# A change to a kernel

A Trainium2 kernel in raw Bass for eight cores. Each change is traced through the code before it is run; then its result is given, and at the end why.

## The inputs

From the reference program:

~~~python
D_MODEL = 1024
BATCH = 1
SEQ = 1024
DEPTH = 2
CONV_WIDTH = 5
NORM_EPS = 1e-5
SSD_HEADS = 16
SSD_HEAD_DIM = 64
SSD_INNER = SSD_HEADS * SSD_HEAD_DIM
SSD_STATE = 128
SSD_GROUPS = 2
SSD_CHUNK = 128
SSD_CONV_CH = SSD_INNER + 2 * SSD_GROUPS * SSD_STATE
GDN_HEADS = 8
GDN_HEAD_DIM = 128
GDN_INNER = GDN_HEADS * GDN_HEAD_DIM
GDN_CHUNK = 64
GDN_CONV_CH = 3 * GDN_INNER
EVEN_SPLITS = (SSD_INNER, SSD_CONV_CH, 2 * SSD_HEADS, GDN_CONV_CH, GDN_INNER, 2 * GDN_HEADS, 2 * GDN_HEADS)
EVEN_IN_COLS = sum(EVEN_SPLITS)
EVEN_MIX_WIDTH = SSD_INNER + GDN_INNER
ATTN_HEADS = 16
ATTN_KV_HEADS = 4
ATTN_REP = ATTN_HEADS // ATTN_KV_HEADS
ATTN_HEAD_DIM = 64
ATTN_WINDOW = 128
ATTN_BLOCK = ATTN_WINDOW
ATTN_SPLITS = (ATTN_HEADS * ATTN_HEAD_DIM, ATTN_KV_HEADS * ATTN_HEAD_DIM, ATTN_KV_HEADS * ATTN_HEAD_DIM)
ATTN_IN_COLS = sum(ATTN_SPLITS)
D_FF = 4 * D_MODEL
N_EVEN = (DEPTH + 1) // 2
N_ODD = DEPTH // 2
DEEPNORM_ALPHA = (2 * DEPTH) ** 0.25
~~~

The reference program's inputs, by name, type and shape, before any split over the cores:

~~~text
x: float32 [1, 1024, 1024]
even_w_in: float32 [1, 1024, 6720]
ssd_conv_w: float32 [1, 5, 1536]
ssd_conv_b: float32 [1, 1536]
ssd_dt_bias: float32 [1, 2, 16]
ssd_a_log: float32 [1, 2, 16]
ssd_d: float32 [1, 16]
ssd_norm_w: float32 [1, 1024]
gdn_conv_w: float32 [1, 5, 3072]
gdn_dt_bias: float32 [1, 2, 8]
gdn_a_log: float32 [1, 2, 8]
gdn_norm_w: float32 [1, 128]
even_w_out: float32 [1, 2048, 1024]
attn_w_qkv: float32 [1, 1024, 1536]
attn_sink: float32 [1, 16]
attn_w_o: float32 [1, 1024, 1024]
ln_mix_g: float32 [2, 1024]
ln_mix_b: float32 [2, 1024]
mlp_w1: float32 [2, 1024, 4096]
mlp_w2: float32 [2, 4096, 1024]
ln_ffn_g: float32 [2, 1024]
ln_ffn_b: float32 [2, 1024]
~~~

## The kernel

This version passes the check below. Parts that the changes do not touch are left out, as marked.

~~~python
from contextlib import ExitStack
import concourse.bass as bass
import concourse.mybir as mybir
import numpy as np
F32 = mybir.dt.float32
F32R = mybir.dt.float32r
ALU = mybir.AluOpType
ACT = mybir.ActivationFunctionType
AX = mybir.AxisListType.X
CORES = 8
P = 128
S = 1024
D = 1024
# ... lines 14 to 16 left out
WIN = NW * P
KT = D // P
HALF = 512
CONV = 5
PAD = CONV // 2
EPS = 1e-5
ALPHA = 4 ** 0.25
SSD_H, SSD_HD, SSD_G, SSD_N = 16, 64, 2, 128
# ... lines 25 to 35 left out
SLAB = 256
RING = 2
# ... lines 38 to 46 left out
BLK = P + 2 * PAD
WCOLS = WIN + 2 * PAD
TOK = WCOLS + NO * BLK
F_TAKE, F_KEEP, F_LAST, F_OWN, FLAGS = 0, NO, 2 * NO, 2 * NO + 1, 2 * NO + 1 + NW
ATTN_HEADS, ATTN_KV, ATTN_HD = 16, 4, 64
FF = 4 * D
# ... lines 53 to 58 left out
    def sb(self, name, shape, dt=F32):
        return self.ctx.enter_context(self.nc.sbuf_tensor(f"{self.name}_{name}", shape, dt))
    def sem(self, name):
        self.sems.append(self.nc.alloc_semaphore(name=f"{self.name}_{name}"))
        return self.sems[-1]
# ... lines 64 to 69 left out
def product(pe, out, wh, wl, xh, xl, first=True, last=True):
    pe.matmul(out, wh, xh, start=first, stop=False)
    pe.matmul(out, wh, xl, start=False, stop=False)
    return pe.matmul(out, wl, xh, start=False, stop=last)
def phase_masks(nc, A, mem):
    masks = {"le": (1, -1, 0), "gt": (-1, 1, -1), "ge": (-1, 1, 0), "lt": (1, -1, -1)}
    with ExitStack() as ctx:
# ... lines 77 to 80 left out
        with nc.Block() as block:
            @block.sync
            def _(sp):
# ... lines 84 to 86 left out
            def _(pool):
# ... lines 88 to 98 left out
def token_cols(c):
    first = PAD + c * P if c < NW else WCOLS + (c - NW) * BLK + PAD
    return slice(first, first + P)
class Tile:
    def __init__(self, n, slab, half, name, col, turn):
        self.n, self.slab, self.half, self.name = n, slab, half, name
# ... lines 105 to 117 left out
    def groups(self):
        half = (TOK - WCOLS) // 2
# ... lines 120 to 122 left out
    for slab, (name, col) in enumerate(IN_SLABS):
# ... lines 124 to 127 left out
def phase_in(nc, A, mem):
    ps, ident, flags = mem["ps"], mem["ident"], mem["flags"]
# ... lines 130 to 140 left out
    with ExitStack() as ctx:
        ph = Phase(nc, ctx, "in")
        sb, sem = ph.sb, ph.sem
        xh, xl = sb("xh", [P, KT, TOK], F32R), sb("xl", [P, KT, TOK], F32R)
        raw = sb("raw", [P, RING, KT * SLAB])
        wh, wl = sb("wh", [P, RING, KT * SLAB], F32R), sb("wl", [P, RING, KT * SLAB], F32R)
# ... lines 147 to 164 left out
        s_xl = sem("xl_done")
# ... lines 166 to 174 left out
        s_sum = sem("sum")
# ... lines 176 to 178 left out
        s_wh = sem("wh_done")
# ... lines 180 to 196 left out
        PIECE = KT * SLAB // 4
# ... lines 198 to 217 left out
        with nc.Block() as block:
            @block.sync
            def _(sp):
# ... lines 221 to 247 left out
            def _(pool):
# ... lines 249 to 251 left out
            def _(pe):
                def narrow_products():
                    pe.wait_ge(s_wl, split_count(NARROW_AT))
                    for c in (0, *range(NW, NT)):
# ... lines 256 to 258 left out
                        first = token_cols(c).start
# ... lines 260 to 335 left out
            def _(act):
# ... lines 337 to 343 left out
                def high(j):
# ... lines 345 to 374 left out
                def evacuate(t):
# ... lines 376 to 390 left out
                    ins = act.activation(out[:, 0:WCOLS], ps[:, b, 0:WCOLS], ACT.Copy)
                    if t.full:
                        ins = act.activation(out[:, WCOLS:].rearrange("p (g n) -> p g n", g=2),
# ... lines 394 to 398 left out
                    ins = act.activation(acc[:, 0:WIN], out[:, PAD:PAD + WIN], ACT.Copy, scale=tap)
                    if t.full:
                        ins = act.activation(acc[:, WIN:].rearrange("p (i n) -> p i n", n=P),
# ... lines 402 to 476 left out
            def _(dve):
# ... lines 478 to 484 left out
                def low(j):
# ... lines 486 to 491 left out
                def done(ins):
                    nonlocal n
                    n += 1
                    ins.then_inc(s_nv, 1)
                    dve.wait_ge(s_nv, n)
# ... lines 497 to 521 left out
                def convolve(t):
# ... lines 523 to 530 left out
                    for j in [j for j in range(CONV) if j != PAD]:
                        for v in when:
                            out = acc[:, 0:WIN] if v == 0 else sums[:, v - 1, :]
                            src = buf[:, j:j + WIN] if v == 0 else outside[:, v - 1, j:j + P]
                            if when[v]:
                                dve.wait_ge(s_tap, when[v])
                            ins = dve.scalar_tensor_tensor(out=out, in0=src, scalar=weight(v, j), in1=out, op0=ALU.mult,
# ... lines 538 to 568 left out
def phase_ssd(nc, A, mem):
    ps, flags, y = mem["ps"], mem["flags"], mem["mix"]
    W = SSD_H * SSD_HD
    GW = W // SSD_G
# ... lines 573 to 576 left out
    with ExitStack() as ctx:
        ph = Phase(nc, ctx, "sd")
        sb, sem = ph.sb, ph.sem
# ... lines 580 to 640 left out
        def cols(name, t, d, g=None):
# ... lines 642 to 645 left out
        with nc.Block() as block:
            @block.sync
            def _(sp):
# ... lines 649 to 662 left out
            def _(pool):
# ... lines 664 to 697 left out
            def _(pe):
# ... lines 699 to 797 left out
            def _(act):
# ... lines 799 to 838 left out
            def _(dve):
# ... lines 840 to 936 left out
def phase_gdn(nc, A, mem):
    ps, ident, flags, mix = mem["ps"], mem["ident"], mem["flags"], mem["mix"]
    B = 32
# ... lines 940 to 946 left out
    GRAMS = ((0, 1), (2, 3), (4, 5, 6, 7))
# ... lines 948 to 951 left out
    with ExitStack() as ctx:
        ph = Phase(nc, ctx, "gd")
        sb, sem = ph.sb, ph.sem
# ... lines 955 to 962 left out
        near, far = (mix[:, n, 0:D].rearrange("p (u i) -> p u i", i=P) for n in range(2)), mix[:, 2, 0:D]
        near = tuple(near)
        far = far.rearrange("p (u i) -> p u i", i=P)
        low, inv = sb("low", [P, 2, B, B]), sb("inv", [P, 2, B, B])
# ... lines 967 to 972 left out
        rest = mem["xt1"][:, 2 * NT * P + 256:].rearrange("p (n i) -> p n i", i=P)
# ... lines 974 to 1001 left out
        s_pxt, s_xt = two("pxt"), two("xt_done")
# ... lines 1003 to 1055 left out
        def half(a, at):
# ... lines 1057 to 1067 left out
        with nc.Block() as block:
            @block.sync
            def _(sp):
# ... lines 1071 to 1134 left out
            def _(pool):
# ... lines 1136 to 1154 left out
            def _(pe):
# ... lines 1156 to 1295 left out
            def _(act):
# ... lines 1297 to 1363 left out
                def scan(p):
# ... lines 1365 to 1370 left out
                    def window_values(s, j):
# ... lines 1372 to 1374 left out
                        for d in range(2):
                            t, c = way(j, d), 2 * p + s + d * GDN_H
                            src = ps[:, leave_bank(s), 2 * d * P:(2 * d + 1) * P]
# ... lines 1378 to 1387 left out
            def _(dve):
# ... lines 1389 to 1405 left out
                def prepare(h):
                    r, g, p, s = h % KEEP, h % 2, h // 2, h % 2
                    def masked(m):
# ... lines 1409 to 1413 left out
                        near = [t for t in GRAMS[m] if t < NW]
# ... lines 1415 to 1479 left out
                def scan(p):
# ... lines 1481 to 1487 left out
                    def outside_update(s, i):
# ... lines 1489 to 1494 left out
                        else:
                            dve.wait_ge(s_run[s], NO * p + i)
                            dve.scalar_tensor_tensor(out=run[:, s, :], in0=run[:, s, :],
                                                     scalar=column("etot", NW + i, H0 + 2 * p + s),
                                                     in1=part, op0=ALU.mult, op1=ALU.add).then_inc(s_run[s], 1)
                    def outside_take(s, i):
# ... lines 1501 to 1507 left out
                        else:
                            dve.wait_ge(s_take[s], (NO + 1) * p + i)
                            dve.scalar_tensor_tensor(out=forward, in0=run[:, s, :], scalar=flag, in1=forward, op0=ALU.mult,
                                                     op1=ALU.add).then_inc(s_take[s], 1)
# ... lines 1512 to 1537 left out
                    def window_from_state(s, j):
                        for d in range(2):
                            t = way(j, d)
                            c = 2 * p + s + d * GDN_H
                            out, src = out_tile(s, t), ps[:, enter_bank(s), (2 * d + 1) * P:(2 * d + 2) * P]
                            output_after(s, j, d)
                            if (j, d) in BEFORE:
                                dve.scalar_tensor_tensor(out=out, in0=src, scalar=einq[:, t, c:c + 1], in1=out, op0=ALU.mult,
                                                         op1=ALU.add).then_inc(s_o[s], 1)
                            else:
                                dve.tensor_scalar(out, src, einq[:, t, c:c + 1], None, ALU.mult).then_inc(s_o[s], 1)
                    def window_update(s, j):
                        dve.wait_ge(s_c[s], NW * p + j + 1)
                        if j < NW - 1:
                            for d in range(2):
# ... lines 1553 to 1556 left out
                                dve.scalar_tensor_tensor(out=to, in0=to, scalar=column("etot", way(j, d), c),
                                                         in1=ps[:, leave_bank(s), 2 * d * P:(2 * d + 1) * P], op0=ALU.mult,
                                                         op1=ALU.add).then_inc(s_st[s], 1)
                    def window_output(s, j):
                        for d in range(2):
# ... lines 1562 to 1564 left out
                            dve.scalar_tensor_tensor(out=out, in0=ps[:, leave_bank(s), (2 * d + 1) * P:(2 * d + 2) * P],
                                                     scalar=rn[:, 2 * p + s, NT + t:NT + t + 1], in1=out, op0=ALU.mult,
                                                     op1=ALU.add).then_inc(s_o[s], 1)
# ... lines 1568 to 1574 left out
class LayerNorm:
# ... lines 1576 to 1587 left out
    def add(self, dve, t, residual, product):
        dve.scalar_tensor_tensor(out=self.acc[:, t, :], in0=residual, scalar=ALPHA, in1=product.rearrange("p b n -> p (b n)"),
                                 op0=ALU.mult, op1=ALU.add).then_inc(self.s_sum, 1)
    def moments(self, dve, t):
        dve.wait_ge(self.s_sum, t + 1)
        for half in range(2):
            dve.bn_stats(self.stats[:, t, half, :], self.acc[:, t, half * HALF:(half + 1) * HALF]).then_inc(self.s_sta, 1)
# ... lines 1595 to 1612 left out
    def plus_shift(self, pool, t):
        pool.wait_ge(self.s_gain, t + 1)
        pool.tensor_tensor(self.acc[:, t, :], self.acc[:, t, :], self.shift[:, :], ALU.add).then_inc(self.s_done, 1)
OUT_SLABS = 2 * D // (2 * P)
PAIRS = FF // (2 * P)
def layer0_jobs():
    jobs = [("out", s) for s in range(OUT_SLABS)] + [("w1", 0)]
# ... lines 1620 to 1622 left out
def phase_layer0(nc, A, mem):
    ps, ident, mix, flags = mem["ps"], mem["ident"], mem["mix"], mem["flags"]
    xt1, xown, xown_t = mem["xt1"][:, :].rearrange("p (k t) -> p k t", k=KT), mem["xown"], \
        mem["xown_t"][:, :].rearrange("p (k t) -> p k t", k=KT)
    MK = 2 * D // P
    SIZE = 2 * D
    RAW = 3
    SPLITS = 3
    GROUPS = 4 * NW
    jobs = layer0_jobs()
    with ExitStack() as ctx:
        ph = Phase(nc, ctx, "l0")
        sb, sem = ph.sb, ph.sem
        raw = sb("raw", [P, RAW, SIZE])
        wh, wl = sb("wh", [P, SPLITS, SIZE], F32R), sb("wl", [P, SPLITS, SIZE], F32R)
# ... lines 1638 to 1644 left out
        pos, sqr = (mem[n][:, 0:2 * WIN].rearrange("p (f t) -> p f t", f=2) for n in ("xown_t", "xown"))
        hh, hl = sb("hh", [P, 2, 2, WIN], F32R), sb("hl", [P, 2, 2, WIN], F32R)
# ... lines 1647 to 1650 left out
        s_raw = [sem(f"raw{n}") for n in range(RAW)]
        s_wh = sem("wh_done")
        s_wl = sem("wl_done")
        s_used = sem("used")
# ... lines 1655 to 1665 left out
        s_hi = sem("hi")
        s_lo = sem("lo")
        s_res = sem("res")
        s_par = sem("par")
        s_xturn = sem("xturn")
        s_xhi = sem("xhi")
        s_xlo = sem("xlo")
        s_m1 = sem("m1")
# ... lines 1674 to 1676 left out
        s_hl = sem("hl_done")
# ... lines 1678 to 1685 left out
        def wait_used(eng, n):
            kind, s = jobs[n]
            if kind == "w1":
                eng.wait_ge(s_m1, 2 * s + 2)
            else:
                eng.wait_ge(s_used, sum(k != "w1" for k, _ in jobs[:n + 1]))
        def wait_block(eng, n, t):
            if t < NW - 1:
                eng.wait_ge(s_block, (0 if jobs[n][0] == "out" else NW - 1) + t + 1)
            else:
                wait_used(eng, n)
        def banks(b):
            return ps[:, b:b + 2, :].rearrange("p b (k c) -> p (b k) c", c=P)
        with nc.Block() as block:
            @block.sync
            def _(sp):
                def load(n):
                    kind, s = jobs[n]
                    if n >= RAW:
                        sp.wait_ge(s_wl, n - RAW + 1)
                    sp.dma_start(raw[:, n % RAW], A[{"out": "w_out", "w1": "w1_0", "w2": "w2_0"}[kind]][s]
                                 ).then_inc(s_raw[n % RAW], 16)
                sp.dma_start(gw[:, :], A["gdn_norm_w"].partition_broadcast(P)).then_inc(s_gw, 16)
                load(0)
                for t in range(NW):
                    sp.dma_start(gate[:, t, :], A["scr"][t * P:(t + 1) * P, SCR["gate"]:SCR["gate"] + D]).then_inc(s_gate, 16)
# ... lines 1712 to 1726 left out
                sp.dma_start(mem["w_k"][:, :], A["w_kv"][0][:, 0:L1_SIZE // 2]).then_inc(s_wk, 16)
                sp.wait_ge(s_wk, 16)
            @block.gpsimd
            def _(pool):
                pool.memset(eps[:, :], EPS).then_inc(s_eps, 1)
                def split(n):
                    pool.wait_ge(s_wh, n + 1)
                    pool.tensor_tensor(wl[:, n % SPLITS], raw[:, n % RAW], wh[:, n % SPLITS].bitcast(F32), ALU.subtract
                                       ).then_inc(s_wl, 1)
                def gated(t):
# ... lines 1737 to 1743 left out
                    pool.tensor_tensor(g, g, mix[:, t, D:], ALU.mult).then_inc(s_gated, 1)
# ... lines 1745 to 1762 left out
            def _(pe):
# ... lines 1764 to 1773 left out
                def rows_times(n, first, last, hi, lo):
                    for t in range(NW):
                        for half in range(2):
                            for k in range(2):
                                w = slice(k * D + half * HALF, k * D + (half + 1) * HALF)
                                ins = product(pe, ps[:, 2 * t + half, :], hi(k, t), lo(k, t), wh[:, n % SPLITS, w], wl[:, n % SPLITS, w],
                                              first and k == 0, last and k == 1)
                        if last and t < NW - 1:
                            ins.then_inc(s_block, 1)
                    ins.then_inc(s_used, 1)
# ... lines 1784 to 1788 left out
                def hidden(n, s):
                    pe.wait_ge(s_wl, n + 1)
                    for f in range(2):
                        e = 2 * s + f
                        if s == 0:
                            pe.wait_ge(s_xlo, NW)
                        else:
                            pe.wait_ge(s_pos, e - 1)
                        for k in range(KT):
                            w = slice(k * 2 * P + f * P, k * 2 * P + (f + 1) * P)
                            ins = product(pe, ps[:, 6 + f, 0:WIN], wh[:, n % SPLITS, w], wl[:, n % SPLITS, w], xh[:, k, :], xl[:, k, :],
                                          k == 0, k == KT - 1)
                        ins.then_inc(s_m1, 1)
                def second(n, s):
                    pe.wait_ge(s_wl, n + 1)
                    pe.wait_ge(s_hl, 2 * s + 2)
                    rows_times(n, s == 0, s == PAIRS - 1, lambda k, t: hh[:, s % 2, k, t * P:(t + 1) * P],
                               lambda k, t: hl[:, s % 2, k, t * P:(t + 1) * P])
                for G in range(2 * NW):
                    turn(G)
                for n, (kind, s) in enumerate(jobs):
                    if kind == "out":
# ... lines 1811 to 1814 left out
                        if s == OUT_SLABS - 1:
                            for t in range(NW):
# ... lines 1817 to 1821 left out
                                last.then_inc(s_xturn, 1)
# ... lines 1823 to 1838 left out
            def _(act):
                def square(t):
                    if t >= 1:
                        act.wait_ge(s_osum, t)
                    act.activation(osq[:, :], mix[:, t, D:], ACT.Square).then_inc(s_osq, 1)
# ... lines 1844 to 1847 left out
                def high(G):
                    quarter, t = divmod(G, NW)
                    act.wait_ge(s_turn, G + 1)
                    act.activation(mh[:, 4 * quarter:4 * quarter + 4, t * P:(t + 1) * P],
                                   ps[:, 6 + G % 2, :].rearrange("p (k c) -> p k c", c=P), ACT.Copy).then_inc(s_hi, 1)
                def split(n):
                    if n >= len(jobs):
                        return
                    act.wait_ge(s_raw[n % RAW], 16 * (n // RAW + 1))
                    if n >= SPLITS:
                        wait_used(act, n - SPLITS)
                    act.activation(wh[:, n % SPLITS], raw[:, n % RAW], ACT.Copy).then_inc(s_wh, 1)
# ... lines 1860 to 1880 left out
                for t in range(NW):
                    act.wait_ge(s_xturn, t + 1)
                    act.activation(xh[:, :, t * P:(t + 1) * P], banks(6), ACT.Copy).then_inc(s_xhi, 1)
                def relu(e):
                    act.wait_ge(s_m1, e + 1)
                    if e >= 2:
                        act.wait_ge(s_sqr, e - 1)
                    act.activation(pos[:, e % 2, :], ps[:, 6 + e % 2, 0:WIN], ACT.Relu).then_inc(s_pos, 1)
                def high_hidden(e):
                    s, f = divmod(e, 2)
                    act.wait_ge(s_sqr, e + 1)
                    if s >= 2:
                        wait_used(act, jobs.index(("w2", s - 2)))
                    act.activation(hh[:, s % 2, f, :], sqr[:, f, :], ACT.Copy).then_inc(s_hh, 1)
# ... lines 1895 to 1906 left out
                for t in range(NW):
                    act.wait_ge(s_yturn, t + 1)
                    act.activation(xt1[:, :, t * P:(t + 1) * P], banks(6), ACT.Copy).then_inc(s_yt, 1)
                act.wait_ge(s_oturn, 1)
                act.activation(xown_t[:, :, :], banks(0), ACT.Copy).then_inc(s_ot, 1)
# ... lines 1912 to 1914 left out
            def _(dve):
                def low(G):
                    quarter, t = divmod(G, NW)
                    out = (slice(None), slice(4 * quarter, 4 * quarter + 4), slice(t * P, (t + 1) * P))
                    dve.wait_ge(s_hi, G + 1)
                    dve.tensor_tensor(ml[out], ps[:, 6 + G % 2, :].rearrange("p (k c) -> p k c", c=P),
                                      mh[out].bitcast(F32), ALU.subtract).then_inc(s_lo, 1)
                for G in range(2 * NW):
                    low(G)
                for t in range(NW):
                    dve.wait_ge(s_osq, t + 1)
                    dve.tensor_reduce(sums[:, t, :], by_head(osq[:, :]), AX, ALU.add).then_inc(s_osum, 1)
# ... lines 1927 to 1929 left out
                for t in range(NW):
                    dve.wait_ge(s_rec, t + 1)
                    dve.wait_ge(s_gated, 2 * t + 2)
                    dve.tensor_tensor(by_head(mix[:, t, D:]), by_head(gate[:, t, :]),
                                      rec[:, t, :].unsqueeze(2).broadcast_to([P, GDN_H, GDN_D]), ALU.mult).then_inc(s_rows, 1)
                for G in range(2 * NW, GROUPS):
                    low(G)
                dve.wait_ge(s_res, 16)
                dve.wait_ge(s_par, 32)
                for t in range(NW):
                    wait_block(dve, OUT_SLABS - 1, t)
                    ln1.add(dve, t, res[:, t, :], ps[:, 2 * t:2 * t + 2, :])
# ... lines 1942 to 1946 left out
                for t in range(NW):
                    out = (slice(None), slice(None), slice(t * P, (t + 1) * P))
                    dve.wait_ge(s_xhi, t + 1)
                    dve.tensor_tensor(xl[out], banks(6), xh[out].bitcast(F32), ALU.subtract).then_inc(s_xlo, 1)
                def low_hidden(e):
                    s, f = divmod(e, 2)
                    dve.wait_ge(s_hh, e + 1)
                    dve.tensor_tensor(hl[:, s % 2, f, :], sqr[:, f, :], hh[:, s % 2, f, :].bitcast(F32), ALU.subtract
                                      ).then_inc(s_hl, 1)
                for e in range(2 * PAIRS):
                    f = e % 2
                    dve.wait_ge(s_pos, e + 1)
                    if e >= 2:
                        dve.wait_ge(s_hl, e - 1)
                    dve.tensor_tensor(sqr[:, f, :], pos[:, f, :], pos[:, f, :], ALU.mult).then_inc(s_sqr, 1)
                    if e >= 1:
                        low_hidden(e - 1)
                low_hidden(2 * PAIRS - 1)
                dve.wait_ge(s_par, 64)
                dve.wait_ge(ln1.s_done, NW)
                for t in range(NW):
                    wait_block(dve, len(jobs) - 1, t)
                    ln2.add(dve, t, acc[:, t, :], ps[:, 2 * t:2 * t + 2, :])
# ... lines 1970 to 1974 left out
                for t in range(NW):
# ... lines 1976 to 1979 left out
                    else:
                        dve.wait_ge(s_own, t)
                        dve.scalar_tensor_tensor(out=xown[:, :], in0=acc[:, t, :], scalar=own, in1=xown[:, :], op0=ALU.mult,
                                                 op1=ALU.add).then_inc(s_own, 1)
                dve.wait_ge(s_own, NW)
L1_SIZE = 4 * D
L1_PARTS = FF // HALF
def layer1_jobs():
    jobs = [("kv", 0), ("q", 0), ("q", 1), ("o", 0), ("o", 1), ("w1", 0)]
# ... lines 1989 to 1994 stand in the diff
        mem["xown_t"][:, :].rearrange("p (k t) -> p k t", k=KT)
    HEADS, KV, HD = ATTN_HEADS, ATTN_KV, ATTN_HD
# ... lines 1997 to 2028 stand in the diff
        s_rel = sem("rel")
        s_near = sem("near_done")
        s_proj = sem("proj")
        s_in = sem("in")
        s_s = sem("s")
        s_bias = sem("bias")
        s_max = sem("max")
        s_exp = sem("exp")
# ... lines 2037 to 2040 left out
        s_o = sem("o")
        s_row = sem("row_done")
        s_aturn = sem("aturn")
        s_at = sem("at_done")
        s_xturn = sem("xturn")
        s_xt = sem("xt_done")
        s_m1 = sem("m1")
        s_pos = sem("pos_done")
        s_h = sem("h_done")
# ... lines 2050 to 2084 stand in the diff
            @block.gpsimd
            def _(pool):
                pool.memset(eps[:, :], EPS).then_inc(s_eps, 1)
                pool.iota(near[:, :], pattern=[[-1, WIN]], base=0, channel_multiplier=1,
# ... lines 2089 to 2115 stand in the diff
                    if g == 0:
                        pe.wait_ge(s_in, 6)
                    else:
                        pe.wait_ge(s_in, 7)
                        pe.wait_ge(s_bias, REP * g)
                    half = slice((g % 2) * HD, (g % 2 + 1) * HD)
                    for r in range(REP):
                        last = pe.matmul(ps[:, r, 0:WIN], qt[half, 4 * (g // 2) + r, :], kt[half, g // 2, :],
                                         start=True, stop=True)
                    last.then_inc(s_s, 1)
                def turn(g):
                    pe.wait_ge(s_exp, REP * (g + 1))
                    for b in range(NW):
# ... lines 2129 to 2131 left out
                        for r in range(REP):
                            last = pe.transpose(ps[:, 4 + c % 2, r * P:(r + 1) * P], prob[:, g % 2, r, b * P:(b + 1) * P],
# ... lines 2134 to 2146 left out
                queries(1)
                for g in range(KV):
                    if g + 1 < KV:
                        scores(g + 1)
                    turn(g)
                    values(g)
                for half in range(2):
                    pe.wait_ge(s_row, 2 * half + 2)
                    for k in range(4):
# ... lines 2156 to 2208 stand in the diff
                    act.wait_ge(s_proj, f + 1)
                    act.activation(kt[:, f, :], ps[:, f, 0:WIN], ACT.Copy).then_inc(s_in, 1)
                for t in range(NW):
                    act.wait_ge(s_proj, 3 + t)
                    act.activation(vt[:, t, :], ps[:, 2 + t, 0:GW], ACT.Copy).then_inc(s_in, 1)
                for s in range(2):
                    act.wait_ge(s_proj, 6 + s)
                    act.activation(qt[:, 4 * s:4 * s + 4, :], ps[:, 5 + s, :].rearrange("p (j q) -> p j q", j=4), ACT.Copy,
                                   scale=HD ** -0.5).then_inc(s_in, 1)
                def exponentials(g):
                    act.wait_ge(s_max, 4 * g + 3)
                    for r in range(REP):
                        act.activation(prob[:, g % 2, r, :], prob[:, g % 2, r, :], ACT.Exp, bias=ntop[:, g, r:r + 1],
                                       accum_out=den[:, g, r:r + 1]).then_inc(s_exp, 1)
                    act.wait_ge(s_max, 4 * g + 4)
                    act.activation(esink[:, g], lift[:, g], ACT.Exp).then_inc(s_es, 1)
                def turned_out(g):
                    for b in range(NW):
                        c = g * NW + b
                        act.wait_ge(s_pt, c + 1)
# ... lines 2229 to 2262 stand in the diff
            def _(dve):
                n = 0
                def done(ins):
                    nonlocal n
                    n += 1
                    ins.then_inc(s_near, 1)
                    dve.wait_ge(s_near, n)
                done(dve.tensor_scalar(shift[:, 0:1], flags[:, F_OWN + 1:F_OWN + 2], float(P), None, ALU.mult))
                done(dve.tensor_scalar(shift[:, 1:2], flags[:, F_OWN + 2:F_OWN + 3], float(2 * P), None, ALU.mult))
# ... lines 2272 to 2281 stand in the diff
                    dve.wait_ge(s_s, g + 1)
                    if g >= 2:
                        dve.wait_ge(s_pt, NW * (g - 1))
                    for r in range(REP):
                        k = g * REP + r
                        dve.scalar_tensor_tensor(out=prob[:, g % 2, r, :], in0=near[:, :], scalar=slope[:, k:k + 1],
                                                 in1=ps[:, r, 0:WIN], op0=ALU.mult, op1=ALU.add).then_inc(s_bias, 1)
                    dve.wait_ge(s_bias, REP * (g + 1))
                    dve.tensor_reduce(top[:, g], prob[:, g % 2], AX, ALU.max).then_inc(s_max, 1)
# ... lines 2291 to 2294 left out
                    dve.tensor_tensor(lift[:, g], sink[:, heads], top[:, g], ALU.subtract).then_inc(s_max, 1)
                def output(g):
                    dve.wait_ge(s_es, g + 1)
                    dve.wait_ge(s_exp, REP * (g + 1))
                    dve.tensor_tensor(rec[:, g], den[:, g], esink[:, g], ALU.add).then_inc(s_den, 1)
                    dve.wait_ge(s_den, 2 * g + 1)
                    dve.reciprocal(rec[:, g], rec[:, g]).then_inc(s_den, 1)
                    dve.wait_ge(s_den, 2 * g + 2)
                    dve.wait_ge(s_o, g + 1)
                    dve.tensor_tensor(ao[:, g * GW:(g + 1) * GW].rearrange("p (r d) -> p r d", r=REP),
                                      ps[:, 6, 0:GW].rearrange("p (r d) -> p r d", r=REP),
                                      rec[:, g].unsqueeze(2).broadcast_to([P, REP, HD]), ALU.mult).then_inc(s_row, 1)
                softmax(0)
                for g in range(KV):
# ... lines 2309 to 2327 stand in the diff
                ln2.scale(dve, 0)
                ln2.times_gain(dve, 0)
                ln2.plus_shift(dve, 0)
def build(nc, A, out):
    Phase.used = []
    with ExitStack() as ctx:
        s_out = nc.alloc_semaphore(name="out_stored")
        mem = {"s_out": s_out, "ps": ctx.enter_context(nc.psum_tensor("ps", [P, 8, HALF], F32))}
# ... lines 2336 to 2340 left out
        for name, shape in (("scr", (S, SCR_COLS)), ("scr_t", (2 * SSD_G * P, WIN)),
                            ("kt", (GDN_H * P, S)), ("qt", (GDN_H * P, WIN)), ("ys", (P, NW, D)), ("fall", (GDN_H, (NT + NW) * P))):
            A[name] = nc.dram_tensor(name, shape, F32, kind="Internal").ap()
        for name, shape in (("xt1", [P, KT * WIN]), ("xown", [P, D]), ("xown_t", [P, KT * P])):
            keep(ctx, name, shape)
        with ExitStack() as part:
# ... lines 2347 to 2353 left out
            keep(part, "mix", [P, NW, 2 * D])
            phase_ssd(nc, A, mem)
            phase_gdn(nc, A, mem)
            keep(part, "w_k", [P, L1_SIZE // 2])
            phase_layer0(nc, A, mem)
            phase_layer1(nc, A, mem, out)
def layout(c, a):
    first = min(max(c - 1, 0), NT - NW)
    x = a["x"][0]
    padded = np.concatenate([np.zeros((PAD, D), x.dtype), x, np.zeros((PAD, D), x.dtype)])
    outside = [(b, 0) for b in range(first)] + [(b, 1) for b in range(NT - 1, first + NW - 1, -1)]
    rows = [padded[first * P:first * P + WCOLS]]
# ... lines 2366 to 2369 left out
    def cols(name, direction):
        n = SSD_H if name == "dt" else GDN_H
        return w[:, :, COL[name] + direction * n:COL[name] + (direction + 1) * n]
    narrow = [cols(n, d) for n in ("dt", "a", "b") for d in range(2)]
    narrow += [cols(n, d) for b, d in outside for n in ("dt", "a", "b")]
# ... lines 2375 to 2382 left out
    if first > 0:
        flags[F_TAKE + first - 1] = 1
    for i in range(NO):
        flags[F_KEEP + i] = i != first
    flags[F_LAST] = first < NO
    flags[F_OWN + c - first] = 1
    return {
        "xt": np.concatenate(rows).T, "xw": x[first * P:first * P + WIN], "flags": flags,
# ... lines 2391 to 2394 left out
def shared(a):
# ... lines 2396 to 2399 left out
    def rows(m, tiles):
        return m.reshape(-1, tiles, P, D).transpose(0, 2, 1, 3).reshape(-1, P, tiles * D)
# ... lines 2402 to 2432 left out
~~~

## The check

Each version is built for the chip and then run in the instruction-level simulator with its race detector on. The run must end, and the outputs must be finite and agree with the reference within bounds. A version can fail by a data race, a semaphore race, a deadlock, NaN or inf, wrong values, a read of memory that it has not written, or a refusal by the build. The simulator fills memory that was never written with NaN and refuses most reads of bytes that still belong to an earlier tile.

## Change 1, to the kernel above

~~~diff
--- before.py
+++ after.py
@@ -1989,6 +1989,8 @@
     for s in range(1, L1_PARTS):
         jobs += [("w1", s), ("w2", s - 1)]
     return jobs + [("w2", L1_PARTS - 1)]
+def layer1_pieces():
+    return [(kind, s, half) for kind, s in layer1_jobs() for half in range(2) if (kind, half) != ("kv", 0)]
 def phase_layer1(nc, A, mem, out):
     ps, ident, flags = mem["ps"], mem["ident"], mem["flags"]
     xt1, xown, xown_t = mem["xt1"][:, :].rearrange("p (k t) -> p k t", k=KT), mem["xown"], \
@@ -1997,32 +1999,46 @@
     REP = HEADS // KV
     GW = REP * HD
     FAR = -1e30
-    RW = 6
+    PIECE = L1_SIZE // 2
+    RAW, SPLITS = 7, 4
     jobs = layer1_jobs()
+    pieces = layer1_pieces()
+    WHOLE = sum(kind in ("kv", "q") for kind, _, _ in pieces)
+    BY_POOL = (0, 1, 2, 3, 4, 5, 7) + tuple(range(9, len(pieces) - WHOLE, 4))
     with ExitStack() as ctx:
         ph = Phase(nc, ctx, "l1")
         sb, sem = ph.sb, ph.sem
-        w = sb("w", [P, RW, L1_SIZE])
+        w = sb("w", [P, RAW - 1, PIECE])
+        wh, wl = sb("wh", [P, SPLITS, PIECE], F32R), sb("wl", [P, SPLITS, PIECE], F32R)
         kt, qt = sb("kt", [P, 2, WIN]), sb("qt", [P, HEADS // 2, P])
         vt = sb("vt", [P, NW, GW])
-        near, away, far = sb("near", [P, WIN]), sb("away", [P, WIN]), sb("far", [P, WIN])
+        near = sb("near", [P, WIN])
         shift = sb("shift", [P, 2])
         slope, sink = sb("slope", [P, HEADS]), sb("sink", [P, HEADS])
         prob = sb("prob", [P, 2, REP, WIN])
+        away, far = prob[:, 1, 0, :], prob[:, 1, 1, :]
         pt = sb("pt", [P, NW, REP * P])
         top, ntop, lift, esink, den, rec = (sb(n, [P, KV, REP]) for n in ("top", "ntop", "lift", "esink", "den", "rec"))
-        ao, ao_t = sb("ao", [P, D]), sb("ao_t", [P, KT, P])
+        ao = mem["xt1"][:, 2 * D:3 * D]
+        aoh, aol = sb("aoh", [P, KT, P], F32R), sb("aol", [P, KT, P], F32R)
         mix = mem["mix"]
         x2, y = mix[:, 2:3, 0:D], mix[:, 2:3, D:]
         par = [mix[:, t, half * D:(half + 1) * D] for t in range(2) for half in range(2)]
-        x2_t = sb("x2_t", [P, KT, P])
-        pos, h = (mem["w_k"][:, n * D:(n + 1) * D].rearrange("p (f c) -> p f c", f=2) for n in range(2))
-        h_t = ao[:, :].rearrange("p (f k c) -> p f k c", f=2, k=HALF // P)
+        x2h, x2l = sb("x2h", [P, KT, P], F32R), sb("x2l", [P, KT, P], F32R)
+        pos, h = (mem["xt1"][:, n * D:(n + 1) * D].rearrange("p (f c) -> p f c", f=2) for n in range(2))
+        hh, hl = (a[:, :, :].rearrange("p (f k) c -> p f k c", f=2) for a in (aoh, aol))
         eps = sb("eps", [P, 1])
         ln1 = LayerNorm(ph, "ln1", x2, 1, par[0], par[1], eps[:, 0:1])
         ln2 = LayerNorm(ph, "ln2", y, 1, par[2], par[3], eps[:, 0:1])
-        s_w = [sem(f"w{n}") for n in range(RW)]
+        s_w = [sem(f"w{n}") for n in range(RAW)]
         s_used = sem("used")
+        s_w1 = sem("w1_half")
+        s_wh = sem("wh_done")
+        s_wl_pool = sem("wl_pool")
+        s_wl_dve = sem("wl_dve")
+        s_al = sem("al_done")
+        s_xl = sem("xl_done")
+        s_hl = sem("hl_done")
         s_sink = sem("sink")
         s_par = sem("par")
         s_eps = sem("eps")
@@ -2050,35 +2066,52 @@
         s_hturn = sem("hturn")
         s_ht = sem("ht_done")
         s_out = mem["s_out"]
-        def wait_used(eng, n):
-            kind, s = jobs[n]
+        def slot(m):
+            return mem["w_k"][:, :] if m % RAW == RAW - 1 else w[:, m % RAW, :]
+        def wait_raw(eng, m):
+            eng.wait_ge(s_w[m % RAW], 16 * (m // RAW + 1))
+        def wait_used(eng, m):
+            kind, s, half = pieces[m]
             if kind in ("kv", "q"):
                 eng.wait_ge(s_proj, 2 + NW if kind == "kv" else 2 + NW + s + 1)
             elif kind == "w1":
-                eng.wait_ge(s_m1, s + 1)
+                eng.wait_ge((s_w1, s_m1)[half], s + 1)
             else:
-                eng.wait_ge(s_used, sum(k in ("o", "w2") for k, _ in jobs[:n + 1]))
+                eng.wait_ge(s_used, sum(k in ("o", "w2") for k, _, _ in pieces[:m + 1]))
+        def wait_free(eng, m):
+            (wait_used if m < WHOLE else wait_split)(eng, m)
+        def wait_split(eng, m):
+            j = m - WHOLE
+            if j in BY_POOL:
+                eng.wait_ge(s_wl_pool, BY_POOL.index(j) + 1)
+            else:
+                eng.wait_ge(s_wl_dve, j + 1 - sum(i < j for i in BY_POOL))
+        def rest(eng, j, done):
+            m = WHOLE + j
+            eng.wait_ge(s_wh, j + 1)
+            eng.tensor_tensor(wl[:, j % SPLITS], slot(m), wh[:, j % SPLITS].bitcast(F32), ALU.subtract).then_inc(done, 1)
         def banks(b):
             return ps[:, b:b + 2, :].rearrange("p b (k c) -> p (b k) c", c=P)
         with nc.Block() as block:
             @block.sync
             def _(sp):
-                def load(n):
-                    kind, s = jobs[n]
-                    if n >= RW:
-                        wait_used(sp, n - RW)
+                def load(m):
+                    kind, s, half = pieces[m]
+                    if m == RAW - 1:
+                        sp.wait_ge(s_proj, 2)
+                    elif m >= RAW:
+                        wait_free(sp, m - RAW)
                     src = {"kv": "w_kv", "q": "w_q", "o": "w_o", "w1": "w1_1", "w2": "w2_1"}[kind]
-                    cols = slice(L1_SIZE // 2 if kind == "kv" else 0, L1_SIZE)
-                    sp.dma_start(w[:, n % RW, cols], A[src][s][:, cols]).then_inc(s_w[n % RW], 16)
-                load(0)
-                load(1)
+                    sp.dma_start(slot(m), A[src][s][:, half * PIECE:(half + 1) * PIECE]).then_inc(s_w[m % RAW], 16)
+                for m in range(3):
+                    load(m)
                 sp.dma_start(sink[:, :], A["attn_sink"].partition_broadcast(P)).then_inc(s_sink, 16)
-                for n in range(2, RW):
-                    load(n)
+                for m in range(3, RAW):
+                    load(m)
                 for b, a in zip(par, ("ln_mix_g1", "ln_mix_b1", "ln_ffn_g1", "ln_ffn_b1")):
                     sp.dma_start(b[:, :], A[a].partition_broadcast(P)).then_inc(s_par, 16)
-                for n in range(RW, len(jobs)):
-                    load(n)
+                for m in range(RAW, len(pieces)):
+                    load(m)
                 sp.wait_ge(ln2.s_done, 1)
                 sp.dma_start(out, y[:, 0, :]).then_inc(s_out, 16)
                 sp.wait_ge(s_out, 16)
@@ -2089,27 +2122,29 @@
                           allow_small_or_imprecise_dtypes=True).then_inc(s_rel, 1)
                 for k in range(HEADS):
                     pool.memset(slope[:, k:k + 1], 2.0 ** (-8.0 * (k + 1) / HEADS)).then_inc(s_rel, 1)
+                for j in BY_POOL:
+                    rest(pool, j, s_wl_pool)
             @block.tensor
             def _(pe):
-                def slab(n):
-                    pe.wait_ge(s_w[n % RW], 16 * (n // RW + 1))
-                    return w[:, n % RW, :]
                 for f in range(2):
                     for k in range(KT):
                         last = pe.matmul(ps[:, f, 0:WIN], mem["w_k"][:, k * GW + f * P:k * GW + (f + 1) * P], xt1[:, k, :],
                                          start=k == 0, stop=k == KT - 1)
                     last.then_inc(s_proj, 1)
-                kv = slab(0)
+                wait_raw(pe, 0)
+                kv = slot(0)
                 for t in range(NW):
                     for k in range(KT):
                         last = pe.matmul(ps[:, 2 + t, 0:GW], xt1[:, k, t * P:(t + 1) * P],
-                                         kv[:, (KT + k) * GW:(KT + k + 1) * GW], start=k == 0, stop=k == KT - 1)
+                                         kv[:, k * GW:(k + 1) * GW], start=k == 0, stop=k == KT - 1)
                     last.then_inc(s_proj, 1)
                 def queries(s):
-                    q = slab(1 + s)
+                    for half in range(2):
+                        wait_raw(pe, 1 + 2 * s + half)
                     for j in range(4):
                         for k in range(KT):
-                            last = pe.matmul(ps[:, 5 + s, j * P:(j + 1) * P], q[:, k * HALF + j * P:k * HALF + (j + 1) * P],
+                            half, c = divmod(k * HALF + j * P, PIECE)
+                            last = pe.matmul(ps[:, 5 + s, j * P:(j + 1) * P], slot(1 + 2 * s + half)[:, c:c + P],
                                              xown_t[:, k, :], start=k == 0, stop=k == KT - 1)
                     last.then_inc(s_proj, 1)
                 def scores(g):
@@ -2156,53 +2191,58 @@
                         c = (4 * half + k) * P
                         last = pe.transpose(ps[:, 4 + half, k * P:(k + 1) * P], ao[:, c:c + P], ident[:, :])
                     last.then_inc(s_aturn, 1)
+                def rows_times(kind, s, bank, hi, lo, first, last):
+                    for half in range(2):
+                        m = pieces.index((kind, s, half))
+                        wait_split(pe, m)
+                        high, low = wh[:, (m - WHOLE) % SPLITS], wl[:, (m - WHOLE) % SPLITS]
+                        for k in range(2):
+                            for n in range(2):
+                                c = slice(k * D + n * HALF, k * D + (n + 1) * HALF)
+                                ins = product(pe, ps[:, bank + n, :], hi[:, 2 * half + k, :], lo[:, 2 * half + k, :], high[:, c], low[:, c],
+                                              first and half == 0 and k == 0, last and half == 1 and k == 1)
+                        ins.then_inc(s_used, 1)
                 for s in range(2):
-                    o = slab(3 + s)
-                    pe.wait_ge(s_at, s + 1)
-                    for k in range(4):
-                        for half in range(2):
-                            last = pe.matmul(ps[:, half, :], ao_t[:, 4 * s + k, :],
-                                             o[:, k * D + half * HALF:k * D + (half + 1) * HALF],
-                                             start=s == 0 and k == 0, stop=s == 1 and k == 3)
-                    last.then_inc(s_used, 1)
+                    pe.wait_ge(s_al, s + 1)
+                    rows_times("o", s, 0, aoh[:, 4 * s:4 * s + 4, :], aol[:, 4 * s:4 * s + 4, :], s == 0, s == 1)
                 pe.wait_ge(ln1.s_done, 1)
                 for k in range(KT):
                     last = pe.transpose(banks(6)[:, k, :], x2[:, 0, k * P:(k + 1) * P], ident[:, :])
-                last.then_inc(s_xturn, 1)
-                pe.wait_ge(s_xt, 1)
+                    if k % 4 == 3:
+                        last.then_inc(s_xturn, 1)
                 def turn_hidden(s):
                     pe.wait_ge(s_h, s + 1)
                     if s >= 2:
-                        pe.wait_ge(s_ht, s - 1)
+                        pe.wait_ge(s_hl, s - 1)
                     for k in range(4):
                         last = pe.transpose(ps[:, 6 + s % 2, k * P:(k + 1) * P], h[:, s % 2, k * P:(k + 1) * P], ident[:, :])
                     last.then_inc(s_hturn, 1)
-                def hidden(n, s):
-                    w1 = slab(n)
+                def hidden(s):
                     if s >= 2:
                         pe.wait_ge(s_pos, s - 1)
-                    for k in range(KT):
-                        if k == KT // 2 and s >= 1:
-                            turn_hidden(s - 1)
-                        last = pe.matmul(ps[:, 4 + s % 2, :], x2_t[:, k, :], w1[:, k * HALF:(k + 1) * HALF],
-                                         start=k == 0, stop=k == KT - 1)
-                    last.then_inc(s_m1, 1)
-                def second(n, s):
-                    w2 = slab(n)
+                    for half in range(2):
+                        m = pieces.index(("w1", s, half))
+                        wait_split(pe, m)
+                        high, low = wh[:, (m - WHOLE) % SPLITS], wl[:, (m - WHOLE) % SPLITS]
+                        for k in range(4):
+                            if s == 0 and k == 0:
+                                pe.wait_ge(s_xl, half + 1)
+                            if half == 0 and k == 2 and s >= 1:
+                                turn_hidden(s - 1)
+                            c = slice(k * HALF, (k + 1) * HALF)
+                            last = product(pe, ps[:, 4 + s % 2, :], x2h[:, 4 * half + k, :], x2l[:, 4 * half + k, :], high[:, c], low[:, c],
+                                           half == 0 and k == 0, half == 1 and k == 3)
+                        last.then_inc((s_w1, s_m1)[half], 1)
+                def second(s):
                     if s == L1_PARTS - 1:
                         turn_hidden(s)
-                    pe.wait_ge(s_ht, s + 1)
-                    for k in range(4):
-                        for half in range(2):
-                            last = pe.matmul(ps[:, 2 + half, :], h_t[:, s % 2, k, :],
-                                             w2[:, k * D + half * HALF:k * D + (half + 1) * HALF],
-                                             start=s == 0 and k == 0, stop=s == L1_PARTS - 1 and k == 3)
-                    last.then_inc(s_used, 1)
-                for n, (kind, s) in enumerate(jobs):
+                    pe.wait_ge(s_hl, s + 1)
+                    rows_times("w2", s, 2, hh[:, s % 2], hl[:, s % 2], s == 0, s == L1_PARTS - 1)
+                for kind, s in jobs:
                     if kind == "w1":
-                        hidden(n, s)
+                        hidden(s)
                     if kind == "w2":
-                        second(n, s)
+                        second(s)
             @block.scalar
             def _(act):
                 for f in range(2):
@@ -2229,34 +2269,50 @@
                         if g >= 1:
                             act.wait_ge(s_o, g)
                         act.activation(pt[:, b, :], ps[:, 4 + c % 2, :], ACT.Copy).then_inc(s_pe, 1)
+                def split(j):
+                    m = WHOLE + j
+                    if m >= len(pieces):
+                        return
+                    wait_raw(act, m)
+                    if j >= SPLITS:
+                        wait_used(act, m - SPLITS)
+                    act.activation(wh[:, j % SPLITS], slot(m), ACT.Copy).then_inc(s_wh, 1)
                 exponentials(0)
                 for g in range(KV):
                     turned_out(g)
                     if g + 1 < KV:
                         exponentials(g + 1)
+                    split(g)
                 for half in range(2):
                     act.wait_ge(s_aturn, half + 1)
-                    act.activation(ao_t[:, 4 * half:4 * half + 4, :], ps[:, 4 + half, :].rearrange("p (k c) -> p k c", c=P),
+                    act.activation(aoh[:, 4 * half:4 * half + 4, :], ps[:, 4 + half, :].rearrange("p (k c) -> p k c", c=P),
                                    ACT.Copy).then_inc(s_at, 1)
+                for j in range(4, 8):
+                    split(j)
                 act.wait_ge(s_eps, 1)
                 ln1.deviation(act, 0)
                 ln1.normalize(act, 0)
-                act.wait_ge(s_xturn, 1)
-                act.activation(x2_t[:, :, :], banks(6), ACT.Copy).then_inc(s_xt, 1)
+                for half in range(2):
+                    act.wait_ge(s_xturn, half + 1)
+                    act.activation(x2h[:, 4 * half:4 * half + 4, :], ps[:, 6 + half, :].rearrange("p (k c) -> p k c", c=P),
+                                   ACT.Copy).then_inc(s_xt, 1)
                 def relu(s):
                     act.wait_ge(s_m1, s + 1)
                     if s >= 2:
                         act.wait_ge(s_h, s - 1)
                     act.activation(pos[:, s % 2, :], ps[:, 4 + s % 2, :], ACT.Relu).then_inc(s_pos, 1)
-                relu(0)
                 for s in range(L1_PARTS):
+                    relu(s)
+                    if s >= 1:
+                        split(4 * s + 7)
+                    split(4 * s + 8)
+                    split(4 * s + 9)
                     act.wait_ge(s_hturn, s + 1)
                     if s >= 2:
-                        wait_used(act, jobs.index(("w2", s - 2)))
-                    act.activation(h_t[:, s % 2], ps[:, 6 + s % 2, :].rearrange("p (k c) -> p k c", c=P), ACT.Copy
+                        wait_used(act, pieces.index(("w2", s - 2, 1)))
+                    act.activation(hh[:, s % 2], ps[:, 6 + s % 2, :].rearrange("p (k c) -> p k c", c=P), ACT.Copy
                                    ).then_inc(s_ht, 1)
-                    if s + 1 < L1_PARTS:
-                        relu(s + 1)
+                    split(4 * s + 10)
                 ln2.deviation(act, 0)
                 ln2.normalize(act, 0)
             @block.vector
@@ -2272,10 +2328,10 @@
                 done(dve.tensor_tensor(shift[:, 0:1], shift[:, 0:1], shift[:, 1:2], ALU.add))
                 dve.wait_ge(s_rel, HEADS + 1)
                 done(dve.tensor_scalar(near[:, :], near[:, :], shift[:, 0:1], None, ALU.add))
-                done(dve.scalar_tensor_tensor(out=away[:, :], in0=near[:, :], scalar=-1.0, in1=near[:, :], op0=ALU.mult,
+                done(dve.scalar_tensor_tensor(out=away, in0=near[:, :], scalar=-1.0, in1=near[:, :], op0=ALU.mult,
                                               op1=ALU.min))
-                done(dve.tensor_scalar(far[:, :], away[:, :], float(-P), FAR, ALU.is_lt, ALU.mult))
-                done(dve.tensor_tensor(near[:, :], away[:, :], far[:, :], ALU.add))
+                done(dve.tensor_scalar(far, away, float(-P), FAR, ALU.is_lt, ALU.mult))
+                done(dve.tensor_tensor(near[:, :], away, far, ALU.add))
                 dve.wait_ge(s_sink, 16)
                 def softmax(g):
                     heads = slice(g * REP, (g + 1) * REP)
@@ -2309,19 +2365,45 @@
                     if g + 1 < KV:
                         softmax(g + 1)
                     output(g)
-                wait_used(dve, jobs.index(("o", 1)))
+                def low_rows(half):
+                    k = slice(4 * half, 4 * half + 4)
+                    dve.wait_ge(s_at, half + 1)
+                    dve.tensor_tensor(aol[:, k, :], ps[:, 4 + half, :].rearrange("p (k c) -> p k c", c=P), aoh[:, k, :].bitcast(F32),
+                                      ALU.subtract).then_inc(s_al, 1)
+                def low_x(half):
+                    k = slice(4 * half, 4 * half + 4)
+                    dve.wait_ge(s_xt, half + 1)
+                    dve.tensor_tensor(x2l[:, k, :], ps[:, 6 + half, :].rearrange("p (k c) -> p k c", c=P), x2h[:, k, :].bitcast(F32),
+                                      ALU.subtract).then_inc(s_xl, 1)
+                def low_hidden(s):
+                    dve.wait_ge(s_ht, s + 1)
+                    dve.tensor_tensor(hl[:, s % 2], ps[:, 6 + s % 2, :].rearrange("p (k c) -> p k c", c=P), hh[:, s % 2].bitcast(F32),
+                                      ALU.subtract).then_inc(s_hl, 1)
+                low_rows(0)
+                low_rows(1)
+                rest(dve, 6, s_wl_dve)
+                wait_used(dve, pieces.index(("o", 1, 1)))
                 ln1.add(dve, 0, xown[:, :], ps[:, 0:2, :])
                 ln1.moments(dve, 0)
                 ln1.scale(dve, 0)
                 dve.wait_ge(s_par, 4 * 16)
                 ln1.times_gain(dve, 0)
                 ln1.plus_shift(dve, 0)
+                low_x(0)
+                low_x(1)
                 for s in range(L1_PARTS):
                     dve.wait_ge(s_pos, s + 1)
                     if s >= 2:
                         dve.wait_ge(s_hturn, s - 1)
                     dve.tensor_tensor(h[:, s % 2, :], pos[:, s % 2, :], pos[:, s % 2, :], ALU.mult).then_inc(s_h, 1)
-                wait_used(dve, len(jobs) - 1)
+                    if s >= 1:
+                        rest(dve, 4 * s + 7, s_wl_dve)
+                    if s < L1_PARTS - 1:
+                        rest(dve, 4 * s + 8, s_wl_dve)
+                    low_hidden(s)
+                    if s < L1_PARTS - 1:
+                        rest(dve, 4 * s + 10, s_wl_dve)
+                wait_used(dve, len(pieces) - 1)
                 dve.wait_ge(ln1.s_done, 1)
                 ln2.add(dve, 0, x2[:, 0, :], ps[:, 2:4, :])
                 ln2.moments(dve, 0)
~~~

### Trace

1. Hunks, in order.
 - `layer1_pieces()` adds half-slab pieces.
 - Declarations: `PIECE`, `RAW`, `SPLITS`, `BY_POOL`. `w` becomes [P, 6, 2048]; `wh`/`wl` [P, 4, 2048], `aoh`/`aol` and `x2h`/`x2l` are new. `away`/`far` move into `prob`, and `ao`/`pos`/`h` into `xt1`. New semaphores are added.
 - Helpers `slot`, `wait_raw`, `wait_used`, `wait_free`, `wait_split`, `rest`.
 - SP loads pieces, and slot 6 is `w_k`.
 - Pool runs `rest` for `BY_POOL`.
 - PE uses `rows_times`, two-half `hidden`, and `second`; banks 0-7.
 - ACT gains `split`, and `aoh`, `x2h`, `hh`.
 - DVE gains `low_rows`, `low_x`, `low_hidden`, `rest`.

2. Numbering. L1_SIZE = 4096, PIECE = 2048, L1_PARTS = 8. There are 21 jobs, so 41 pieces with kv half 0 dropped; WHOLE = 5 (m = 0 kv, 1-4 q). With j = m - 5: o is 0-3, w1 0 is 4-5, w1 s is 4s+2 and 4s+3 for s ≥ 1, w2 s is 4s+8 and 4s+9 up to s = 6, and w2 7 is 34-35. Pool takes 0-5, 7, 9, 13, ..., 33. DVE issues 6; 8, 10; 11, 12, 14; ...; 31, 32, 34; 35. For j = 8, `j + 1 - sum(...)` is 9 - 7 = 2, the second DVE split. Every j is made once, in the counted order.

3. Do piece columns match the old slabs? kv half 1 starts at KT·GW = 2048, so `kv[:, k * GW:...]` is right. For q, `divmod(k * HALF + j * P, PIECE)` gives half k//4. For o and w2, `hi[:, 2 * half + k, :]` pairs with column k·D. For w1, `4 * half + k` pairs with k·HALF. Starts and stops cover each bank once. Values agree.

4. Raw slots. Could load 6 overwrite `w_k` while the K product reads it? `sp.wait_ge(s_proj, 2)` follows both K groups. Load 7 waits s_proj 5, loads 8-9 wait 6, 10-11 wait 7. Load 12 waits Pool split 0, and that split waited `s_wh`, so both readers of the slot are done. Load j then waits split j-7. `16 * (m // RAW + 1)` counts each slot from its own semaphore, and slot 6 starts at m = 6.

5. Split slots. `split(j)` for j ≥ 4 waits that piece j-4 was used. For j = 4, s_used ≥ 1 (o0 half 0); for j = 8, s_w1 ≥ 1; for j = 9, s_m1 ≥ 1; for j = 12, s_used ≥ 5. `rest` waits s_wh j+1, which carries the same release for `wl`.

6. Deadlock, first trips. ACT issues splits 0-3 during attention, then `aoh`, then 4-7. PE's o needs s_al 1 and 2, which need only s_at. Splits 6 and 7 need s_used 3 and 4, both from o. DVE `rest` 6 stands before `ln1.add`, and its split does not wait on ln1. No cycle.
 At s = 0: relu(0), splits 8, 9, then hturn 1. PE hidden(1) uses j = 6 and 7, already available. DVE rest 8 follows split 8; low_hidden(0) follows hh; rest 10 follows split 10, which waits s_w1 2 from hidden(1).

7. Middle and last. At s = 1, splits 12 and 13 wait second(0), which needs s_hl 1 and splits 8, 9, all issued. Then hturn 2 needs hidden(2), whose j = 10 DVE made after low_hidden(0). At s = 6, hidden(7) needs j = 30 (DVE at s = 5) and j = 31 (DVE at s = 6), while split(31) waits s_m1 7. At s = 7, split(35) waits s_m1 8; 36-38 return. second(7) needs 34, 35 and s_hl 8, all made. The queues drain.

8. PSUM. Bank 4 or 5 is read by ACT and then DVE for `aoh`/`aol`; does hidden(0) write bank 4 too early? `pe.wait_ge(s_al, s + 1)` closes it. `low_rows(half)` waits s_at for that bank, so ACT and DVE are never in the same bank together. Banks 6 and 7 go the same way with s_xt and s_xl, and turn_hidden(s ≥ 2) waits s_hl s-1.

9. Aliases. `ao` in `xt1` is first written by `output(0)` after `s_o`; the V products precede it on PE, and the Trainium skill's tensor engine page says matmuls complete in program order. `pos` and `h` follow s_m1. `away`/`far` in `prob[:, 1]` are closed by `done`, which waits after the last read. `hh`/`hl` over `aoh`/`aol` are written after turn_hidden, which follows o. `hl` and `hh` reuse waits w2 s-2 half 1.

10. Operands. `rest` is the same subtract as layer 0's `split`, with both inputs in SBUF at partition 0. The DVE subtractions take one PSUM and one SBUF input, legal by the PSUM page. The products take F32R on both sides.

11. Space, with NW = 3 (`F_OWN + 2` is the last own flag used, and WIN = 384). Layer 1, bytes per partition: w 49152, wh 32768, wl 32768, kt 3072, qt 4096, vt 3072, near 1536, prob 12288, pt 6144, aoh/aol/x2h/x2l 16384. Sum 161280.

12. Still live from `build`, the large ones: xt1 12288, xown 4096, xown_t 4096, mix 24576, w_k 8192. Sum 53248. Together 214528, before slope, sink, shift, six 64-byte statistics, eps, the LayerNorm tensors, the identity and the other small tensors of `build`.

13. The limit. The Trainium skill's SBUF page gives 224 KiB active less 16 KiB of DMA-descriptor scratch, 208 KiB = 212992 bytes. The total is over by 1536 bytes on the large tensors alone. Does a release close this? `mix` and `w_k` are held by `part` across `phase_layer1`, and xt1/xown/xown_t by `ctx`; all are named inside the phase. Nothing printed frees them.

14. The old version for comparison: w 98304, small tensors as before, near/away/far 4608, ao/ao_t/x2_t 12288. That is 143872 in the phase and 197120 with the large persistent ones, so it fits. A seventh 16384-byte slab would not have fitted in 212992, which agrees with RW = 6. The change adds 17408 bytes net, more than the roughly 15,700 that this sum leaves. Whether the build's nc reserves less scratch is not in the printed lines.

15. Weighing. Ordering, counts, banks and aliases all close. The one fault met is the space sum, which arises at allocation, before anything runs. The forecast is a refusal for lack of SBUF; the doubt is a smaller scratch reserve, in which case the version should pass.

Verdict before the run: the build refuses it (chance of passing: 42 in 100).

### Result

The version passed the check.

## Why change 1 passed

A near version deadlocked:

~~~text
DeadlockException: Deadlock detected!
simulate(): machine quiescent with 27 timeline(s) still parked — deadlock:
  core 0 I-13195: parked on SemWait { wait: SyncWait { sync_type: semaphore, id: 178, ant_name: Some("l1_wl_pool"), wait_mode: sem_ge_imm, wait_value: Some(5), wait_reg: None }, receive_overhead_ns: 0 }
  core 0 I-13276: parked on SemWait { wait: SyncWait { sync_type: semaphore, id: 177, ant_name: Some("l1_wh_done"), wait_mode: sem_ge_imm, wait_value: Some(5), wait_reg: None }, receive_overhead_ns: 35 }
[cut]
~~~

From that version to this one (the hunks that bear on the fault; 5 others are left out):

~~~diff
--- before.py
+++ after.py
@@ -2284,10 +2284,9 @@
                         exponentials(g + 1)
                     split(g)
-                split(4)
                 for half in range(2):
                     act.wait_ge(s_aturn, half + 1)
                     act.activation(aoh[:, 4 * half:4 * half + 4, :], ps[:, 4 + half, :].rearrange("p (k c) -> p k c", c=P),
                                    ACT.Copy).then_inc(s_at, 1)
-                for j in range(5, 8):
+                for j in range(4, 8):
                     split(j)
                 act.wait_ge(s_eps, 1)
~~~

The placement of `split(4)` on ACT is a point where this version could have stopped, as the near version did. Four `wh` slots exist (`SPLITS` is 4), so `split(4)` executes `wait_used(act, m - SPLITS)` for the first half of `o` slab 0, which is `s_used` at 1. PE raises that inside `rows_times("o", 0, ...)`, after `pe.wait_ge(s_al, s + 1)`. DVE raises `s_al` only after `s_at`, and ACT raises `s_at` in the `aoh` copies. Here those copies stand before `for j in range(4, 8):`, so the chain runs forward.

The near version had `split(4)` ahead of the copies. ACT waited for PE, PE for DVE, and DVE for an ACT instruction queued behind that wait. Four splits were done, so `l1_wh_done` stayed at 4. The wait for 5 in the message is Pool's `rest` for j = 4. The wait for `l1_wl_pool` at 5 is likely SP's load that reuses the raw slot of j = 4. The waits on `s_used`, `s_al` and `s_at` are not in the visible part of the message.

The rule comes from the code: on one in-order queue, a slot-release wait must not precede the instruction that its release depends on.

On a chip. No chip run of this version is shown, and a pass in the simulator leaves that open.

The trace in hindsight. Step 13 went wrong: "The total is over by 1536 bytes on the large tensors alone." The addition holds: 161280 and 53248 make 214528. What was assumed was that the build enforces 212992. The SBUF page gives that as 224 KiB active less 16 KiB of DMA-descriptor scratch; the build accepted more, so by this sum it did not hold back the whole 16 KiB here. 224 KiB is 229376, and the total lies below it. The same page ties the scratch to SWDGE, and every printed DMA is issued by `sp`, which was not weighed. The printed code does not state the allocator's limit, so the step supported a doubt and not a refusal. Step 15 then called that sum a fault and rested its forecast on it.

Step 14's remark that a seventh slab's failure to fit "agrees with RW = 6" was a guess about motive, used as support.

Step 6 did close the deadlock correctly, by placing splits 4-7 after `aoh`; its chain and the counts of steps 2, 4, 5 and 7 recount correctly.

To carry over. When a ring of split buffers is refilled from an in-order engine queue, trace each refill's release wait back to its producers and check that none of them is queued later on that same engine. A space total between 208 and 224 KiB did not by itself bring a refusal here.
